# A change to a kernel

A Trainium2 kernel in raw Bass. Each change is traced through the code before it is run; then its result is given, and at the end why.

## The inputs

From the reference program:

~~~python
D_MODEL = 1024
BATCH = 1
SEQ = 512
DEPTH = 1
A_HEADS = 8
A_HEAD_DIM = 64
A_WIDTH = A_HEADS * A_HEAD_DIM
IDX_HEADS = 8
IDX_DIM = 32
INDEX_TOPK = 256
SPARSE_Q_BLOCK = 64
N_BUCKETS = 32
MAX_DISTANCE = 128
B_HEADS = 4
B_KEY_DIM = 64
B_VAL_DIM = 128
B_KEY_WIDTH = B_HEADS * B_KEY_DIM
B_WIDTH = B_HEADS * B_VAL_DIM
GATE_RANK = 16
GATE_TEMP = 16.0
GLA_CHUNK = 64
MIX_WIDTH = A_WIDTH + B_WIDTH
PROJ_SPLITS = (A_WIDTH, A_WIDTH, A_WIDTH,
               IDX_HEADS * IDX_DIM, IDX_DIM, IDX_HEADS,
               B_KEY_WIDTH, B_KEY_WIDTH, B_WIDTH,
               GATE_RANK, B_WIDTH)
PROJ_WIDTH = 3 * A_WIDTH + IDX_HEADS * IDX_DIM + IDX_DIM + IDX_HEADS + 2 * B_KEY_WIDTH + B_WIDTH + GATE_RANK + B_WIDTH
N_GROUPS = 4
EXPERTS_PER_GROUP = 8
N_EXPERTS = N_GROUPS * EXPERTS_PER_GROUP
EXPERT_TOPK = 2
D_EXPERT = 256
EPS = 1e-6
MLA_HEADS = 8
MLA_Q_LORA = 256
MLA_KV_LORA = 128
MLA_NOPE = 64
MLA_ROPE = 32
MLA_V = 64
MLA_QK = MLA_NOPE + MLA_ROPE
FOX_HEADS = 8
def setup_inputs(seed=0):
    out = dict(first_inputs(seed))
    for name, value in second_inputs(seed + 1).items():
        if name != "x":
            out[name + "_2"] = value
    return out
def setup_inputs(seed=0):
    import zlib
    import numpy as np
    out = dict(_drawn_inputs(seed))
    spreads = {}
    factors = {'q_norm_g': 5.814,
     'k_norm_g': 8.0,
     'gla_out_norm_g': 2.752,
     'b_router_group': 2.872,
     'b_router_expert': 6.195,
     'g_mix_norm_2': 6.075,
     'g_q_lat_2': 8.0,
     'g_kv_lat_2': 7.858,
     'g_final_2': 7.938,
     'g_ffn_norm_2': 4.161}
    for name, (base, spread) in spreads.items():
        noise = np.random.default_rng([zlib.crc32(name.encode()), seed]).standard_normal(out[name].shape)
        drawn = base * np.exp(spread * noise) if base else spread * noise
        out[name] = __import__('jax').numpy.asarray(drawn.astype(out[name].dtype))
    for name, factor in factors.items():
        out[name] = (out[name] * factor).astype(out[name].dtype)
    return out
~~~

## The kernel

This version passes the check below. Parts that the changes do not touch are left out, as marked.

~~~python
from contextlib import ExitStack
import numpy as np
import concourse.bass as bass
from concourse import mybir
F32 = mybir.dt.float32
I32 = mybir.dt.int32
BF16 = mybir.dt.bfloat16
F32R = mybir.dt.float32r
ALU = mybir.AluOpType
ACT = mybir.ActivationFunctionType
AX = mybir.AxisListType
P = 128
S = 512
T = S // P
D = 1024
KC = D // P
# ... lines 17 to 36 left out
    inv_freq = np.power(np.float32(10000.0), -np.arange(16, dtype=np.float32) / np.float32(16)).astype(np.float32)
# ... lines 38 to 40 left out
        self.sem, self.n, self.eng = sem, 0, None
# ... lines 42 to 51 left out
def bcast(ap, n):
    return ap.partition_broadcast(n)
def build_program(nc, *args, stop_after=None):
    names = _INS + list(_CONSTS)
    I = dict(zip(names, args[:len(names)]))
    out = args[len(names)]
    with ExitStack() as ctx:
        K = State()
        K.nc, K.I, K.out = nc, I, out
# ... lines 61 to 66 left out
        def sem(name):
            return ctx.enter_context(nc.semaphore(name))
        def dram(name, shape):
            return nc.dram_tensor(name, shape, F32, kind="Internal").ap()
        K.sb, K.dram = sb, dram
        K.big, K.big_parts = sb_and_parts("big", 18432)
        x_res, K.x_parts = sb_and_parts("x_res", T * D)
        K.x = x_res[:, :].rearrange("p (t d) -> p t d", t=T)
        K.hr = sb("h_rows", T * D)[:, :].rearrange("p (t d) -> p t d", t=T)
        ht, K.ht_parts = sb_and_parts("h_cols", T * D)
        K.ht = ht[:, :].rearrange("p (c s) -> p c s", c=KC)
        K.ht2 = K.ht.rearrange("p c s -> p (c s)")
        K.heads, K.heads_parts = sb_and_parts("heads", 10240)
        K.qt = K.heads[:, 0:4096].rearrange("p (h s) -> p h s", h=HEADS)
        K.kt = K.heads[:, 4096:8192].rearrange("p (h s) -> p h s", h=HEADS)
        K.v = K.heads[:, 8192:10240].rearrange("p (t d) -> p t d", t=T)
        K.keep = sb("keep_mask", T * S)[:, :].rearrange("p (t s) -> p t s", t=T)
        K.small = sb("small", 2048)
        junk, K.junk_parts = sb_and_parts("junk", 2 * D)
        K.junk = junk[:, :].rearrange("p (b d) -> p b d", b=2)
        K.spare, K.spare_parts = sb_and_parts("spare", 2 * D)
        K.mod_row = sb("mod_row", 512, parts=1)
        K.gain = sb("gain", D)
        K.shift = sb("shift", D)
        K.ident = sb("ident", P)
        K.tri = sb("tri_strict", P)
        K.tri_incl = sb("tri_incl", P)
        K.ones = sb("ones", P)
        K.iota = sb("iota", P)
        K.causal = sb("causal", S)
        K.token_id = sb("token_id", T)
        K.desc = sb("desc", 8)
        K.eps = sb("eps", 1)
        K.half_pi = sb("half_pi", 1)
        K.cond_cols = sb("cond", KC)
        K.bank = [ctx.enter_context(nc.psum_tensor(f"bank{i}", [P, 512], F32)) for i in range(8)]
        K.dve, K.act, K.pool = (Chain(sem(f"{n}_step")) for n in ("vector", "scalar", "pool"))
        K.slot = [K.big[:, 0:4096], K.big[:, 4096:8192]]
        K.scr = K.big[:, 8192:18432]
        K.w_in_slot = [sem("weights_in_slot0"), sem("weights_in_slot1")]
        K.products = sem("products_ready")
        K.row_sems = {tag: [sem(f"{tag}_{n}") for n in ("gathered_even", "gathered_odd", "scattered")]
                      for tag in ("moe1", "moe2")}
        K.over_sems = {tag: [sem(f"{tag}_over_{n}") for n in ("gathered", "scattered")] for tag in ("moe1", "moe2")}
        K.n_products = 0
        K.job_end = []
        K.jobs = []
        K.next_load = 0
        K.next_job = 0
        K.h_dram = dram("h_scratch", [S, D])
        K.acc_dram = dram("acc_scratch", [S, D])
        K.mod_dram = dram("mod_scratch", [6 * D])
        K.forget_dram = dram("forget_rows", [HEADS, S])
        K.bias_once = dram("bias_rows", [HEADS, BIAS_COLS])
        K.bias_dram = dram("bias_scratch", [P, HEADS, BIAS_COLS])
        list_jobs(K)
        K.fill_of = [16 * sum(len(job) for job in K.jobs[g % 2:g + 1:2]) for g in range(len(K.jobs))]
# ... lines 124 to 139 left out
    I = K.I
# ... lines 141 to 164 left out
def load_jobs(K, sp, n):
    for _ in range(n):
        g = K.next_load
        if g >= 2:
            sp.wait_ge(K.products, K.job_end[g - 2])
        for place, src in K.jobs[g]:
            sp.dma_start(place(K.slot[g % 2]), src).then_inc(K.w_in_slot[g % 2], 16)
        K.next_load += 1
# ... lines 173 to 177 left out
def product(K, mm):
    mm.then_inc(K.products, 1)
    K.n_products += 1
    return K.n_products
def end_job(K):
    K.job_end.append(K.n_products)
# ... lines 184 to 186 left out
    nc, I = K.nc, K.I
# ... lines 188 to 191 left out
    K.cond = K.cond_cols[:, :]
    craw = K.small[:, 24:24 + KC]
    K.rel = K.scr[0:N_BUCKETS, 7168:7168 + HEADS]
    K.hot = K.scr[0:N_BUCKETS, 7200:7200 + BIAS_COLS]
    bias_rows = K.scr[0:HEADS, 7840:7840 + BIAS_COLS]
    bias_in, bias_sb, bias_out = s("bias_arrived"), s("bias_rows_ready"), s("bias_stored")
    K.x_in, K.gain1_in, K.bias_out = x_in, gain_in, bias_out
# ... lines 199 to 284 left out
def mixers(K):
    nc, I = K.nc, K.I
    C, NCH = 64, S // 64
    s = K.sem
    taken, scored = s("mix_copied"), s("mix_scored")
    key_copies = s("mix_key_weights_copied")
    gate_w_in, vectors_in = s("gla_gate_weights_arrived"), s("mix_vectors_arrived")
# ... lines 292 to 297 left out
    K.bias_spread = s("bias_spread")
    K.bias_in = s("bias_matrix_arrived")
    iqT = K.heads[:, 0:1024].rearrange("p (j s) -> p j s", j=2)
    ikT = K.heads[:, 1024:1536]
# ... lines 302 to 308 stand in the diff
    gla_ss, gla_sd = K.small[:, 224:240], K.small[:, 240:256]
    K.gla_rs = gla_ss
    gains = K.small[:, 256:384].rearrange("p (n d) -> p n d", n=2)
    ss, sd, rs = K.small[:, 384:448], K.small[:, 448:512], K.small[:, 512:576]
# ... lines 313 to 316 left out
    K.rg = K.scr[:, 6144:8192].rearrange("p (t d) -> p t d", t=T)
# ... lines 318 to 323 left out
    K.q_pairs = K.heads[:, 0:2048].rearrange("p (i s) -> p i s", i=4)
# ... lines 325 to 331 stand in the diff
    mod_acc = [K.hr[:, b, 0:512] for b in range(2)]
    sq = K.hr[:, 2:4, 0:512]
    copies, unit_at, bank_user, mod_at = [], [], {}, []
# ... lines 335 to 337 left out
    loop_bank = lambda: 6 + len(copies) % 2
# ... lines 339 to 342 left out
    def taken_by(name):
        return taken, marks[name] + 1
    with nc.Block(no_gpsimd_drain=True) as block:
        @block.tensor
        def _(pe):
            def claim(bank):
                u = len(copies)
                if bank in bank_user:
                    pe.wait_ge(taken, bank_user[bank] + 1)
                bank_user[bank] = u
                return K.bank[bank]
            def finish(mm, name, *copy):
                marks[name] = len(copies)
                copies.append(copy)
                unit_at.append(product(K, mm))
            def unit(name, lhs_rhs, out_of, dest, bank=None, func=ACT.Copy, scale=1.0, bias=0.0):
                out = out_of(claim(len(copies) % 8 if bank is None else bank))
                for c, (lhsT, rhs) in enumerate(lhs_rhs):
                    mm = pe.matmul(out, lhsT, rhs, start=c == 0, stop=c == len(lhs_rhs) - 1)
                finish(mm, name, dest, out, func, scale, bias, None)
            def columns(name, w, c0, n, dest, scale=1.0):
                unit(name, [(w[:, c, c0:c0 + n], K.ht[:, c, :]) for c in range(KC)], lambda b: b[0:n, :], dest, scale=scale)
# ... lines 365 to 372 left out
            def mod_sum(bank=None):
                j = len(mod_at)
                pe.wait_ge(mod_used, 2 * j + 2)
                out = claim(len(copies) % 8 if bank is None else bank)[0:1, :]
                pe.matmul(out, K.ones[:, 0:1], mod_acc[j % 2], start=True, stop=False)
                mm = pe.matmul(out, K.ident[0:MODS, j:j + 1], mod_bias, start=False, stop=True)
                finish(mm, f"mod{j}", K.mod_row[0:1, :], out, ACT.Copy, 1.0, 0.0, j)
# ... lines 380 to 397 stand in the diff
                unit(f"score{i}", [(iqT[g:g + 32, h // 4, P * t:P * t + P], ikT[g:g + 32, 0:n])],
                     lambda b, n=n: b[:, 0:n], relu[:, i % 3, 0:n], func=ACT.Relu)
            pe.wait_ge(vectors_in, 64)
            w = chunked(take_job(K, pe), KC, 512)
            for j in range(2):
                mod_sum()
                columns(f"qb{j}", w, 128 * j, 128, qb[:, j, :])
# ... lines 405 to 484 left out
        def _(act):
            step = K.act.on(act)
            at = [0]
            def copy_until(name):
                while at[0] <= marks[name]:
                    u = at[0]
                    dest, src, func, scale, bias, mod = copies[u]
# ... lines 492 to 550 left out
        def _(dve):
# ... lines 552 to 608 left out
            def norm_rows(n):
# ... lines 610 to 616 left out
                if n == 1:
                    step(ins)
                    step(dve.tensor_tensor(gains[:, 0, :], gains[:, 0, :], gains[:, 1, :], ALU.mult))
# ... lines 620 to 625 stand in the diff
            step(dve.tensor_copy(K.keep[:, 0, 0:P], K.causal[:, S - P:S]))
            step(dve.memset(reset, 1.0))
            step(dve.memset(reset.rearrange("p (c s) -> p c s", s=C)[:, :, 0:1], 0.0))
            for i, (t, h) in enumerate(score_units):
                n = P * (t + 1)
                dve.wait_ge(*taken_by(f"score{i}"))
# ... lines 632 to 681 left out
        def _(pool):
# ... lines 683 to 700 left out
            for t in range(T):
                pool.wait_ge(*taken_by(f"rg{t}"))
# ... lines 703 to 705 left out
        def _(sp):
            def load_mod(first, end):
                for k in range(first, end):
                    j, half = divmod(k, 2)
                    if k >= 2:
                        sp.wait_ge(mod_used, k - 1)
# ... lines 712 to 718 stand in the diff
            sp.dma_start(gains[:, 0, :], bcast(I["q_norm_g"][0], P)).then_inc(vectors_in, 16)
            sp.dma_start(gains[:, 1, :], bcast(I["k_norm_g"][0], P)).then_inc(vectors_in, 16)
            sp.dma_start(mod_bias, I["b_mod_2"][0].rearrange("(j n) -> j n", j=MODS)).then_inc(vectors_in, 16)
            load_mod(2, 4)
            load_jobs(K, sp, 1)
            load_mod(4, 9)
            sp.wait_ge(K.bias_out, 16)
            sp.dma_start(K.bias_dram, bcast(K.bias_once, P)).then_inc(K.bias_spread, 16)
# ... lines 727 to 742 left out
def attention(K, tag, dim, out_col, bias=None, keep=None, loads=(), heads=None, rest=None, rows=None, sums=0, halves=0, pairs=1,
              forget=None):
    nc = K.nc
    s = K.sem
    maxed, expd, turned = s(f"{tag}_max_ready"), s(f"{tag}_probs_ready"), s(f"{tag}_turned_copied")
# ... lines 748 to 888 left out
    K.router_in, K.router_loads = K.sem("router1_weights_arrived"), 2
    K.router_w = chunked(K.small[:, 1408:1408 + 36 * KC], KC, 36)
    bias_rows = [a.rearrange("p (h s) -> p h s", h=4) for a in (K.junk.rearrange("p b d -> p (b d)"), K.spare[:, :])]
    def gate_rows(pool, part):
        step = K.pool.on(pool)
# ... lines 894 to 906 left out
        self.K, self.ring = K, ring
# ... lines 908 to 933 left out
    def products(self, pe, g, lhs_high, lhs_low, banks, before=None, lhs_ready=None):
        K, n, at = self.K, self.groups[g], []
# ... lines 936 to 963 left out
    K.turned_high = K.heads_parts[:, 0:4096].rearrange("p (c s) -> p c s", c=KC)
    low_halves = [a[:, :].rearrange("p (c s) -> p c s", c=KC // 2) for a in (K.junk_parts, K.spare_parts)]
    K.turned_low = [low_halves[c // (KC // 2)][:, c % (KC // 2), :] for c in range(KC)]
# ... lines 967 to 974 left out
        def columns(u):
            t, half = divmod(u, 2)
            return K.turned_high[:, 4 * half:4 * half + 4, P * t:P * t + P], low_halves[half][:, :, P * t:P * t + P]
# ... lines 978 to 994 left out
def output_and_ranks(K, tag, preload, m, width, router, gate=None, gate_ready=None, vectors=(), gain=None,
                     gain_ready=None, scale=None, shift=None, keep_rows=False, shared=None):
    nc, E = K.nc, m.E
    s = K.sem
    added, squares, std, normed, taken = (s(f"{tag}_{n}") for n in ("added", "squares", "std", "rows_normed", "columns_copied"))
    K.rows_stored, K.acc_set = s(f"{tag}_rows_stored"), s(f"{tag}_acc_set")
# ... lines 1001 to 1003 left out
    weights = SplitWeights(K, tag, [K.heads_parts[:, 4096 + 512 * k:4608 + 512 * k] for k in range(8)], [KC, KC])
# ... lines 1005 to 1008 left out
    with nc.Block(no_gpsimd_drain=True) as block:
# ... lines 1010 to 1076 left out
        def _(act):
# ... lines 1078 to 1083 left out
            def columns(t):
                for half in range(2):
                    act.wait_ge(K.products, at_turn[2 * t + half])
                    act.activation(K.ht[:, 4 * half:4 * half + 4, P * t:P * t + P],
                                   K.bank[half][:, :].rearrange("p (k s) -> p k s", k=4), ACT.Copy).then_inc(taken, 1)
# ... lines 1089 to 1186 left out
    K.gain2_in = K.sem("norm2_gain_arrived")
    K.moe1 = ExpertWeights(K, "moe1", K.I["w_exp_gate"], K.I["w_exp_up"], K.I["w_exp_down"])
    K.m1 = m = moe_buffers(K, 32)
# ... lines 1190 to 1211 left out
    m.E = experts
    m.table = flat[:, 0:8 * experts].rearrange("p (t e w) -> p t e w", t=T, w=2)
    m.rank, m.gate, m.chosen, m.work, m.work2 = (
        flat[:, 512 + 256 * n:512 + 256 * n + 4 * experts].rearrange("p (t e) -> p t e", t=T) for n in range(5))
# ... lines 1216 to 1227 left out
def hier_router(K, m):
    I, s = K.I, K.sem
# ... lines 1230 to 1236 left out
    def load(sp):
        sp.dma_start(m.bias[:, 0:4], bcast(I["b_router_group"][0], P)).then_inc(bias_in, 16)
        sp.dma_start(m.bias[:, 4:36], bcast(I["b_router_expert"][0], P)).then_inc(bias_in, 16)
# ... lines 1240 to 1249 left out
    def vector(dve, step, raw):
# ... lines 1251 to 1266 left out
        dve.tensor_tensor(e_exp, e_sel, m.top8[:, :, 6:7].broadcast_to([P, T, EG]), ALU.subtract).then_inc(exp_in, 1)
# ... lines 1268 to 1274 left out
        for dest, per_expert in ((m.gate, e_exp), (m.chosen, picked_e)):
            step(dve.tensor_tensor(dest.rearrange("p t (g e) -> p t g e", g=G),
# ... lines 1277 to 1283 stand in the diff
    ring2 = lambda a, n: a.rearrange("p (b n) -> p b n", b=2)
    xg, ys = ring2(f[:, 0:2048], 2), ring2(f[:, 4096:6144], 2)
# ... lines 1286 to 1288 left out
    idx = K.small[:, 1024:1030].bitcast(I32)
    gate = K.small[:, 1032:1038]
# ... lines 1291 to 1294 left out
    *gathered, scattered = K.row_sems[tag]
    xt_mm, xt_high_ready, xt_low_ready = s(f"{tag}_rows_turned"), s(f"{tag}_rows_high"), s(f"{tag}_rows_low")
    w_high, w_low, w_used = s(f"{tag}_weights_high"), s(f"{tag}_weights_low"), s(f"{tag}_weights_used")
    au_mm, silu_ready, hid_ready = s(f"{tag}_gate_up_product"), s(f"{tag}_silu_ready"), s(f"{tag}_hidden_ready")
# ... lines 1299 to 1316 left out
    with nc.Block(no_gpsimd_drain=True) as block:
# ... lines 1318 to 1381 left out
            def step(i, r, has, fills):
                if has(1):
                    for k in range(PARTS - 1):
                        low(i, r, k)
                if has(0):
                    b = r % 2
                    dve.wait_ge(silu_ready, i + 1)
                    if late(i, 2):
                        dve.wait_ge(ht_mm, i - 1)
                    dve.wait_ge(idx_ready, 2 * i + 2)
                    dve.scalar_tensor_tensor(out=hid[:, b, :], in0=silu[:, b, :], scalar=gate[:, r:r + 1],
                                             in1=b_au[b][:, FE:2 * FE], op0=ALU.mult, op1=ALU.mult).then_inc(hid_ready, 1)
                if has(1):
                    b = (r + 1) % 2
                    for half in range(2):
                        dve.wait_ge(xt_high_ready, 2 * i + (3 + half))
                        part = slice(512 * half, 512 * half + 512)
                        dve.tensor_tensor(xt_low[:, b, part], b_xt[half][:, :], xt_high[:, b, part].bitcast(F32),
                                          ALU.subtract).then_inc(xt_low_ready, 1)
                    low(i, r, PARTS - 1)
                if has(3):
                    if late(i, 3):
                        dve.wait_ge(scattered, 16 * (i - 2))
                    q = (r + 3) % 6
                    dve.wait_ge(list_mm, i + 4)
                    dve.tensor_scalar(idx[:, q:q + 1], b_list[:, 0:1], b_list[:, 1:2], float(NO_TOKEN), ALU.add,
                                      ALU.add).then_inc(idx_ready, 1)
                    dve.tensor_reduce(gate[:, q:q + 1], b_list[:, 2:5], AX.X, ALU.add).then_inc(idx_ready, 1)
                if has(4):
                    b = r % 2
                    if late(i, -2):
                        dve.wait_ge(list_mm, i + 3)
                    dve.tensor_tensor(onehot[:, b, :, :], K.iota[:, :].unsqueeze(1).broadcast_to([P, T, P]),
                                      m.rank[:, :, expert1(i + 4)].broadcast_to([P, T, P]),
                                      ALU.is_equal).then_inc(listed, 1)
                if has(-1):
                    b = (r - 1) % 2
                    dve.wait_ge(y_mm, i)
                    if late(i, 3):
                        dve.wait_ge(scattered, 16 * (i - 2))
                    dve.tensor_copy(ys[:, b, 0:512], b_y[0][:, :]).then_inc(y_dve, 1)
# ... lines 1423 to 1430 left out
            def step(i, r, has, fills):
                if has(-1):
                    b = (r - 1) % 2
                    act.wait_ge(ht_mm, i)
                    if late(i, 3):
                        act.wait_ge(y_mm, i - 2)
                    act.activation(hidt[:, b, :], b_ht[:, 0:FE], ACT.Copy).then_inc(ht_copied, 1)
                if has(1):
                    act.wait_ge(gu_in[(r + 1) % 3], fills(1) * 32)
                    for k in range(PARTS - 1):
                        high(i, r, k)
                if has(0):
                    b = r % 2
                    act.wait_ge(au_mm, i + 1)
                    if late(i, 2):
                        act.wait_ge(hid_ready, i - 1)
                    act.activation(silu[:, b, :], b_au[b][:, 0:FE], ACT.Silu).then_inc(silu_ready, 1)
                if has(1):
                    b = (r + 1) % 2
                    if late(i, 1):
                        act.wait_ge(au_mm, i)
                    for half in range(2):
                        act.wait_ge(xt_mm, 2 * i + (3 + half))
                        act.activation(xt_high[:, b, 512 * half:512 * half + 512], b_xt[half][:, :],
                                       ACT.Copy).then_inc(xt_high_ready, 1)
                    high(i, r, PARTS - 1)
                if has(-1):
                    b = (r - 1) % 2
                    act.wait_ge(y_mm, i)
                    if late(i, 3):
                        act.wait_ge(scattered, 16 * (i - 2))
                    act.activation(ys[:, b, 512:1024], b_y[1][:, :], ACT.Copy).then_inc(y_act, 1)
            all_steps(act, step)
        @block.gpsimd
        def _(pool):
# ... lines 1466 to 1469 left out
            def step(i, r, has, fills):
                if has(3):
                    b, q = (r + 3) % 2, (r + 3) % 6
                    pool.wait_ge(idx_ready, 2 * i + 8)
                    if late(i, -1):
                        pool.wait_ge(xt_mm, 2 * i + 4)
                    pool.sem_inc(row_dmas, 1)
                    pool.indirect_dma_start(out=xg[:, b, :], out_offset=None, in_=K.h_dram,
                                            in_offset=bass.IndirectOffsetOnAxis(idx[:, q:q + 1], 0),
                                            bounds_check=S - 1, oob_is_err=False).then_inc(gathered[b], 16)
                if has(-1):
                    b, q = (r - 1) % 2, (r - 1) % 6
                    pool.wait_ge(y_dve, i)
                    pool.wait_ge(y_act, i)
                    if late(i, 2):
                        pool.wait_ge(scattered, 16 * (i - 1))
                    pool.sem_inc(row_dmas, 1)
                    scatter_add(K, pool, ys[:, b, :], idx[:, q:q + 1]).then_inc(scattered, 16)
            all_steps(pool, step)
            pool.wait_ge(scattered, 16 * E)
        @block.sync
        def _(sp):
            def both(e, r):
                sp.wait_ge(au_mm, e - 2)
                weights.gate_up(sp, e, r % 3)
                if late(e, 4):
                    sp.wait_ge(y_mm, e - 3)
                    weights.down(sp, e - 1, (r - 1) % 3)
            loops = (E - 4) // 3
# ... lines 1499 to 1502 left out
            for e in range(4 + 3 * loops, E):
# ... lines 1504 to 1512 stand in the diff
    w_gate, w_up, w_down = w_gate[0], w_up[0], w_down[0]
# ... lines 1514 to 1517 left out
    idx, gate = K.small[:, 1024:1025].bitcast(I32), K.small[:, 1028:1029]
# ... lines 1519 to 1523 left out
    au_mm, silu_ready, hid_ready, ht_mm, ht_copied = s("gate_up"), s("silu"), s("hidden"), s("hid_turned"), s("hid_copied")
    y_mm, y_taken, gu_in, d_in = s("down"), s("y_taken"), s("gate_up_arrived"), s("down_arrived")
    gathered, scattered = K.over_sems[tag]
# ... lines 1527 to 1535 left out
    with nc.Block() as block:
# ... lines 1537 to 1599 left out
        def _(pool):
            def body(e, b, n):
# ... lines 1602 to 1608 left out
                scatter_add(K, pool, ys, idx).then_inc(scattered, 16)
                pool.wait_ge(scattered, 16 * n + 16)
            each(pool, body)
        @block.sync
        def _(sp):
            most = sp.value_load(m.most[0:1, :], min_val=0, max_val=S)
            with sp.If(most > P):
                with sp.Fori(0, E, 1) as e:
# ... lines 1617 to 1619 left out
                    sp.wait_ge(y_mm, NL * e + NL)
                    sp.sem_inc(experts_done, 1)
# ... lines 1622 to 1630 stand in the diff
        s = K.sem
        flat = K.keep.rearrange("p t s -> p (t s)")
        self.K, self.w_mod = K, K.I["w_mod_2"][0]
        self.w = [chunked(a, KC // 2, MOD) for a in (K.junk.rearrange("p b d -> p (b d)"), K.spare[:, :])]
        self.acc = [flat[:, MOD * n:MOD * n + MOD] for n in range(4)] + [K.gain[:, MOD * n:MOD * n + MOD] for n in range(2)]
        self.bias = K.shift[0:MODS, 0:MOD]
        self.arrived = (s("mod2_even_arrived"), s("mod2_odd_arrived"))
# ... lines 1638 to 1645 left out
    def load(self, sp, count):
        for n in range(self.n_loaded, self.n_loaded + count):
            j, half = self.half(n)
            if n >= 2:
                sp.wait_ge(self.used, n - 1)
            sp.dma_start(self.w[n % 2], self.w_mod[:, MOD * j:MOD * j + MOD].rearrange("(p c) n -> p c n", p=P)
                         [:, KC // 2 * half:KC // 2 * half + KC // 2, :]).then_inc(self.arrived[n % 2], 16)
        self.n_loaded += count
    def work(self, pool, count):
        K = self.K
        step = K.pool.on(pool)
# ... lines 1657 to 1675 left out
        K, n = self.K, self.n_summed
# ... lines 1677 to 1685 left out
    def copy(self, act):
        K, n = self.K, self.n_copied
# ... lines 1688 to 1690 left out
        act.activation(K.mod_row[0:1, :], K.bank[7][0:1, :], ACT.Copy).then_inc(self.copied, 1)
        self.n_copied += 1
    def store(self, sp, count):
        K = self.K
# ... lines 1695 to 1700 left out
def later_heads(K):
    nc, I = K.nc, K.I
    s = K.sem
    DIM, WIDTH = 96, 424
# ... lines 1705 to 1714 stand in the diff
    K.h_high, K.h_low = by_chunks(K.x_parts[:, :]), by_chunks(K.ht_parts[:, :])
    lat = scr[:, 3392:4240].rearrange("p (b n) -> p b n", b=2)
    q_rows = scr[:, 4240:7696].rearrange("p (t h d) -> p t h d", t=T, h=HEADS + 1)
# ... lines 1718 to 1729 stand in the diff
    sin, cos = by_t(small[:, 896:960]), by_t(small[:, 960:1024])
    rot = [small[:, 1152 + 144 * n:1296 + 144 * n].rearrange("p (h j) -> p h j", h=HEADS + 1) for n in range(2)]
    job = K.next_job
    weights = SplitWeights(K, "lat", [K.big_parts[:, 8192 + WIDTH * k:8192 + WIDTH * k + WIDTH] for k in range(KC)], [KC])
    weights.block(0, job, KC, WIDTH, width_used=WIDTH)
    K.rows2 = LaterRows(K)
    at_turn, at_lat, at_latT, at_q, at_kv, at_col, at_sum = [], [], [], [], [], [], []
    with nc.Block(no_gpsimd_drain=True) as block:
        @block.tensor
        def _(pe):
# ... lines 1740 to 1770 left out
            def up(t):
# ... lines 1772 to 1782 left out
                for half in range(2):
                    if t >= 1:
                        pe.wait_ge(rows_taken, 6 * t - 2 + 2 * half)
# ... lines 1786 to 1788 left out
            def turn_heads(t):
                pe.wait_ge(rotated, t + 1)
                pe.wait_ge(rows_taken, 6 * t + 6)
                if t == 0:
                    pe.wait_ge(h_low_ready, 2 * T)
                    pe.wait_ge(lat_squares, 2 * T)
                    pe.wait_ge(turned, T)
                for u in range(4):
                    if t >= 1:
                        pe.wait_ge(columns[u % 2], 2 * t - 1 + u // 2)
                    for k in range(4):
                        h = 4 * (u % 2) + k
# ... lines 1801 to 1806 stand in the diff
            w_q, w_kv = slot[:, 0:1536].rearrange("p (c n) -> p c n", c=2), slot[:, 1536:2560]
# ... lines 1808 to 1819 left out
            end_job(K)
            turn_latent(2)
            up(1)
# ... lines 1823 to 1840 stand in the diff
                eng.wait_ge(K.products, at_col[4 * t + u])
                copy(place[0:DIM, 4 * which:4 * which + 4, P * t:P * t + P],
                     K.bank[2 + u][0:DIM, :].rearrange("p (h s) -> p h s", h=4)).then_inc(columns[which], 1)
        @block.scalar
        def _(act):
            step = K.act.on(act)
            def statistics(t):
# ... lines 1848 to 1850 left out
                act.activation(sd[:, t:t + 1], ss[:, t:t + 1], ACT.Sqrt, scale=1.0 / D, bias=K.eps[:, 0:1]).then_inc(std, 1)
# ... lines 1852 to 1873 left out
            def rows(t):
                for half in range(2):
                    act.wait_ge(K.products, at_q[2 * t + half])
                    act.activation(q_rows[:, t, 4 * half:4 * half + 4, :],
                                   K.bank[6 + half][:, 0:384].rearrange("p (h d) -> p h d", h=4), ACT.Copy,
                                   scale=DIM ** -0.5).then_inc(rows_taken, 1)
                for half in range(2):
# ... lines 1881 to 1883 left out
                    act.activation(K.v[:, t, 256 * half:256 * half + 256].rearrange("p (h d) -> p h d", h=4),
                                   kv[:, :, 64:128], ACT.Copy).then_inc(rows_taken, 1)
            def sines():
                act.wait_ge(sin_in, 1)
                act.activation(sin, by_t(r), ACT.Sin).then_inc(sin_out, 1)
                step(act.activation(turns, r, ACT.Abs))
                act.activation(cos, by_t(turns), ACT.Sin, scale=-1.0, bias=K.half_pi[:, 0:1]).then_inc(sin_out, 1)
            def log_forget():
                act.wait_ge(lat_normed, 2 * T)
                step(act.activation(ftmp, fl, ACT.Abs))
                step(act.activation(ftmp, ftmp, ACT.Exp, scale=-1.0))
                act.activation(ftmp, ftmp, ACT.Ln, bias=K.ones[:, 0:1]).then_inc(lat_std, 1)
            def head_columns(t):
                copy_columns(act, lambda o, i: act.activation(o, i, ACT.Copy), 0, t)
            weights.high(act, 0)
            for t in range(T):
# ... lines 1900 to 1905 stand in the diff
            turned_latent(0)
            high(3)
            latent(2)
# ... lines 1909 to 1915 stand in the diff
            log_forget()
# ... lines 1917 to 1922 left out
            act.wait_ge(columns[0], 2 * T)
        @block.vector
        def _(dve):
# ... lines 1926 to 1932 left out
            def low(t):
                for half in range(2):
                    dve.wait_ge(h_high_ready, 2 * t + half + 1)
                    part = (slice(None), slice(4 * half, 4 * half + 4), slice(P * t, P * t + P))
                    dve.tensor_tensor(K.h_low[part], K.bank[2 * (t % 2) + half][:, :].rearrange("p (k s) -> p k s", k=4),
# ... lines 1938 to 1945 stand in the diff
                step(dve.reciprocal(lat_rs[:, t, :], lat_sd[:, t, :]))
                for n, (part, gain) in enumerate(((slice(0, 256), gq), (slice(256, 384), gkv))):
                    dve.scalar_tensor_tensor(out=lat[:, b, part], in0=lat[:, b, part], scalar=lat_rs[:, t, n:n + 1], in1=gain,
                                             op0=ALU.mult, op1=ALU.mult).then_inc(lat_normed, 1)
            def angles():
                step(dve.tensor_copy(pos, pos_i))
                step(dve.tensor_tensor(by_t(ang), pos.unsqueeze(2).broadcast_to([P, T, 16]),
                                       freq.unsqueeze(1).broadcast_to([P, T, 16]), ALU.mult))
                step(dve.tensor_scalar(turns, ang, 1.0 / TWO_PI, None, ALU.mult))
                step(dve.tensor_scalar(turns, turns, ROUNDER, None, ALU.add))
                step(dve.tensor_scalar(turns, turns, -ROUNDER, None, ALU.add))
                step(dve.scalar_tensor_tensor(out=r, in0=turns, scalar=-PI_PARTS[0], in1=ang, op0=ALU.mult, op1=ALU.add))
                step(dve.scalar_tensor_tensor(out=r, in0=turns, scalar=-PI_PARTS[1], in1=r, op0=ALU.mult, op1=ALU.add))
                step(dve.scalar_tensor_tensor(out=r, in0=turns, scalar=-PI_PARTS[2], in1=r, op0=ALU.mult, op1=ALU.add))
                dve.tensor_scalar(r, r, -3.1415925, 3.1415925, ALU.max, ALU.min).then_inc(sin_in, 1)
            def turn_positions(t):
                if t == 0:
                    dve.wait_ge(sin_out, 2)
                dve.wait_ge(rows_taken, 6 * t + 2)
                x1, x2 = q_rows[:, t, :, 64:80], q_rows[:, t, :, 80:96]
                c, n = (a[:, t, :].unsqueeze(1).broadcast_to([P, HEADS + 1, 16]) for a in (cos, sin))
                rotate(step, dve, x1, x2, c, n, x1, x2, rot)
                dve.tensor_copy(k_rows[:, t % 2, :, 64:96],
                                q_rows[:, t, HEADS:HEADS + 1, 64:96].broadcast_to([P, HEADS, 32])).then_inc(rotated, 1)
            def head_columns(t):
                copy_columns(dve, dve.tensor_copy, 1, t)
            dve.scalar_tensor_tensor(out=K.gain[:, :], in0=K.hr[:, T - 1, :], scalar=1.0, in1=K.gain[:, :], op0=ALU.add,
                                     op1=ALU.mult).then_inc(rows_ready, 1)
            step(dve.memset(K.half_pi[:, :], TWO_PI / 4))
            weights.low(dve, 0)
            dve.wait_ge(rows_ready, 1)
# ... lines 1977 to 2004 stand in the diff
            K.rows2.work(pool, 4)
        @block.sync
        def _(sp):
            for t in range(T):
# ... lines 2009 to 2020 stand in the diff
            K.rows2.load(sp, 1)
            load_jobs(K, sp, 1)
            K.rows2.load(sp, 2)
            load_jobs(K, sp, 1)
            K.rows2.load(sp, 1)
# ... lines 2026 to 2035 left out
def fox_heads(K):
    nc = K.nc
    taken = K.sem("fox_taken")
    rows_stored, K.forget_in = K.sem("fox_forget_stored"), K.sem("fox_forget_arrived")
    q_rows, k_rows = (K.scr[:, a:a + 2048].rearrange("p (t d) -> p t d", t=T) for a in (0, 2048))
    K.pair_rows = (q_rows, k_rows)
    forget_rows = K.shift[0:HEADS, 512:1024]
    K.forget_wide = [a.rearrange("p (h s) -> p h s", h=4) for a in (K.junk.rearrange("p b d -> p (b d)"), K.spare[:, :])]
    at, at_forget = [], []
    weights = SplitWeights(K, "fox", [K.big_parts[:, 12800 + 512 * k:13312 + 512 * k] for k in range(8)], [KC] * 3)
    for n in range(3):
        weights.block(n, K.next_job + n, KC, 512)
    with nc.Block(no_gpsimd_drain=True) as block:
        @block.tensor
        def _(pe):
# ... lines 2051 to 2053 left out
            for n in range(3):
                def before(t):
# ... lines 2056 to 2114 left out
def fox_attention(K):
    fox_heads(K)
    pairs_to_columns(K)
    K.router_in, K.router_loads = K.sem("router2_weights_arrived"), 1
    K.router_w = chunked(K.small[:, 1408:1408 + 64 * KC], KC, 64)
    attention(K, "fox", 64, 512, rows=K.rows2, sums=2, pairs=2, heads=(pair(K.q_pairs), pair(K.k_pairs)),
              forget=lambda h: K.forget_wide[h // 4][:, h % 4, :],
              loads=[(K.router_w, row_blocks(K.I, "w_router_2", 0, 64), K.router_in)])
def merge(K):
# ... lines 2124 to 2158 left out
    weights = SplitWeights(K, "mrg", ring, [4 if what else KC for _, _, what in groups])
# ... lines 2160 to 2166 left out
    with nc.Block(no_gpsimd_drain=True) as block:
        @block.tensor
        def _(pe):
            for g, (half, n, what) in enumerate(groups):
                def before(t):
# ... lines 2172 to 2222 left out
    output_and_ranks(K, "out2", K.moe2, m, 64, grouped_router(K, m), gate=K.gain, gate_ready=(K.gate_in, 16),
                     gain=K.norm4_gain, gain_ready=(K.norm4_in, 48), scale=K.norm4_scale, shift=K.shift[:, :],
# ... lines 2225 to 2229 left out
def grouped_router(K, m):
# ... lines 2231 to 2241 left out
    def load(sp):
        sp.dma_start(m.bias, bcast(I["b_router_2"][0], P)).then_inc(bias_in, 16)
# ... lines 2244 to 2292 left out
    def load(sp):
        for n, name in enumerate(("w_sh_gate_2", "w_sh_up_2")):
            sp.dma_start(w_gate_up[:, :, FE * n:FE * n + FE], row_blocks(K.I, name, 0, FE)).then_inc(gate_up_in, 16)
# ... lines 2296 to 2400 left out
def kernel(**inputs):
# ... lines 2402 to 2406 left out
    for name in _INS + list(_CONSTS):
        a = np.ascontiguousarray(inputs[name] if name in inputs else constants[name])
        arrays[f"in_{name}_dram"] = a
        args.append(nc.dram_tensor(f"in_{name}_dram", a.shape, mybir.dt.from_np(a.dtype), kind="ExternalInput").ap())
    for i, (shape, dtype) in enumerate(_OUTS):
        args.append(nc.dram_tensor(f"out_{i}_dram", shape, mybir.dt.from_np(np.dtype(dtype)), kind="ExternalOutput").ap())
# ... lines 2413 to 2415 left out
~~~

## The check

Each version is built for the chip and then run in the instruction-level simulator with its race detector on. The run must end, and the outputs must be finite and agree with the reference within bounds. A version can fail by a data race, a semaphore race, a deadlock, NaN or inf, wrong values, a read of memory that it has not written, or a refusal by the build. The simulator fills memory that was never written with NaN and refuses most reads of bytes that still belong to an earlier tile. The race detector takes semaphore waits and drains, with what follows from them, as order. Queue order serves between TensorE's matmuls and transposes, except in the row-tile case below; on another engine it does not order a compute instruction's write after an earlier compute instruction's read, whatever the distance. It also counts as data races, when nothing orders them, two engines on one PSUM bank and 32-partition quadrant, reads included; two matmuls from different row tiles of one tiling mode into one bank and quadrant; and two Pool instructions in which different Q7 cores both read or both write the same 16 partitions, the cores being counted from each operand's start partition. A wait on an engine's compute instruction covers its earlier compute instructions. Most reads of SBUF or PSUM bytes last written under another tensor's name are refused, padding included.

## Change 1, to the kernel above

~~~diff
--- before.py
+++ after.py
@@ -302,7 +302,7 @@
     relu = K.hr[:, 0:3, 512:1024]
     iw = K.small[:, 32:64].rearrange("p (t h) -> p t h", t=T)
     top8 = K.small[:, 64:72]
-    glr = K.small[0:16, 1024:1536]
+    low_rank = K.small[0:24, 1024:1536]
     key4 = chunked(K.small[:, 1024:2048], KC, 128)
     gate_b, gla_g = K.small[:, 72:74], K.small[:, 80:208]
     el = K.small[:, 208:224].rearrange("p (j c) -> p j c", j=2)
@@ -325,7 +325,7 @@
     K.k_pairs = K.heads[:, 2048:4096].rearrange("p (i s) -> p i s", i=4)
     reset = K.gain[:, 0:512]
     masked = K.gain[:, 512:768].rearrange("p (o j s) -> p o j s", o=2, j=2)
-    w2 = K.gain[0:16, 768:1024]
+    w2 = K.gain[0:24, 768:1024]
     state = K.shift[:, 0:512].rearrange("p (b j v) -> p b j v", b=2, j=2)
     mod_bias = K.shift[0:MODS, 512:1024]
     mod_w = [chunked(w, KC // 2, MOD) for w in (K.junk.rearrange("p b d -> p (b d)"), K.spare[:, :])]
@@ -380,18 +380,19 @@
                 mod_at.append(K.n_products)
             w = chunked(take_job(K, pe), KC, INDEXER)
             columns("iq0", w, 0, 128, iqT[:, 0, :], scale=32 ** -0.5)
+            pe.wait_ge(key_copies, 2)
+            unit("ik", [(key4[:, c, :], K.ht[:, c, :]) for c in range(KC)], lambda b: b[:, :], ikT)
+            columns("low_rank", w, 288, 24, low_rank)
             columns("iq1", w, 128, 128, iqT[:, 1, :], scale=32 ** -0.5)
-            pe.wait_ge(key_copies, 1)
-            unit("ik", [(key4[:, c, :], K.ht[:, c, :]) for c in range(KC)], lambda b: b[:, :], ikT)
-            columns("glr", w, 296, 16, glr)
+            end_job(K)
+            pe.wait_ge(*taken_by("low_rank"))
+            out = claim(len(copies) % 8)
             for t in range(T):
-                unit(f"iw{t}", [(K.ht[:, c, P * t:P * t + P], w[:, c, 288:296]) for c in range(KC)], lambda b: b[:, 0:8],
-                     iw[:, t, :], scale=8 ** -0.5)
-            end_job(K)
+                mm = pe.transpose(out[:, 24 * t:24 * t + 24], low_rank[:, P * t:P * t + P], K.ident[0:24, 0:24])
+            finish(mm, "iw", iw, out[:, 0:96].rearrange("p (t n) -> p t n", t=T)[:, :, 0:8], ACT.Copy, 8 ** -0.5, 0.0, None)
             pe.wait_ge(gate_w_in, 32)
-            pe.wait_ge(*taken_by("glr"))
             for j in range(2):
-                unit(f"gate{j}", [(w2[:, P * j:P * j + P], glr)], lambda b: b[:, :], z[:, j, :], func=ACT.Identity,
+                unit(f"gate{j}", [(w2[:, P * j:P * j + P], low_rank)], lambda b: b[:, :], z[:, j, :], func=ACT.Identity,
                      bias=gate_b[:, j:j + 1])
             for i, (t, h) in enumerate(score_units):
                 g, n = 32 * (h % 4), P * (t + 1)
@@ -620,6 +621,7 @@
                     ins = dve.tensor_tensor(rows, rows, gains[:, 0, :].unsqueeze(1).broadcast_to([P, 32, 64]), ALU.mult)
                 ins.then_inc(normed, 1)
             dve.wait_ge(K.w_in_slot[0], K.fill_of[0])
+            dve.memset(w2[0:8, :], 0.0).then_inc(key_copies, 1)
             dve.tensor_copy(key4.rearrange("p c (r n) -> p c r n", r=4),
                             chunked(K.slot[0], KC, INDEXER)[:, :, 256:288].unsqueeze(2).broadcast_to([P, KC, 4, 32])
                             ).then_inc(key_copies, 1)
@@ -712,7 +714,7 @@
                     sp.dma_start(mod_w[k % 2], I["w_mod_2"][0][:, MOD * j:MOD * j + MOD].rearrange(
                         "(p c) n -> p c n", p=P)[:, KC // 2 * half:KC // 2 * half + KC // 2, :]).then_inc(mod_in[k % 2], 16)
             load_mod(0, 2)
-            sp.dma_start(w2, I["gla_gate_w2"][0]).then_inc(gate_w_in, 16)
+            sp.dma_start(w2[8:24, :], I["gla_gate_w2"][0]).then_inc(gate_w_in, 16)
             sp.dma_start(gate_b, I["gla_gate_b"][0].rearrange("(j p) -> p j", p=P),
                          allow_slow_non_contiguous=True).then_inc(gate_w_in, 16)
             sp.dma_start(gla_g, bcast(I["gla_out_norm_g"][0], P)).then_inc(vectors_in, 16)
@@ -1277,7 +1279,7 @@
                                    picked_g.unsqueeze(3).broadcast_to([P, T, G, EG]),
                                    per_expert.unsqueeze(2).broadcast_to([P, T, G, EG]), ALU.mult))
     return load, vectors, scalar, vector
-def experts_stage(K, tag, m, weights, init, next_jobs=0):
+def experts_stage(K, tag, m, weights, init, next_vectors=None):
     nc, E = K.nc, m.E
     s = K.sem
     f = K.heads
@@ -1504,9 +1506,11 @@
                 both(e, e)
             sp.wait_ge(y_mm, E - 3)
             weights.down(sp, E - 1, (E - 1) % 3)
-            if next_jobs:
-                sp.wait_ge(au_mm, E)
-                load_jobs(K, sp, next_jobs)
+            if next_vectors:
+                vectors_in, n = next_vectors(sp)
+                sp.wait_ge(scattered, 16 * E)
+                load_jobs(K, sp, 1)
+                sp.wait_ge(vectors_in, n)
 def overflow_stage(K, tag, m, w_gate, w_up, w_down):
     nc, E = K.nc, m.E
     s = lambda n: K.sem(f"{tag}_over_{n}")
@@ -1622,9 +1626,24 @@
 def scatter_add(K, pool, rows, at):
     return pool.indirect_dma_start(out=K.acc_dram, out_offset=bass.IndirectOffsetOnAxis(at, 0), in_=rows, in_offset=None,
                                    bounds_check=S - 1, oob_is_err=False, compute_op=ALU.add)
+def latent_vectors(K):
+    I, small = K.I, K.small
+    arrived = K.sem("lat_vectors_arrived")
+    K.gq, K.gkv, K.b_forget = small[:, 0:256], small[:, 256:384], small[:, 384:392]
+    K.pos_i, K.freq = small[:, 512:516].bitcast(I32), small[:, 520:536]
+    def load(sp):
+        sp.dma_start(K.gq, bcast(I["g_q_lat_2"][0], P)).then_inc(arrived, 16)
+        sp.dma_start(K.gkv, bcast(I["g_kv_lat_2"][0], P)).then_inc(arrived, 16)
+        sp.dma_start(K.b_forget, bcast(I["b_forget_2"][0], P)).then_inc(arrived, 16)
+        sp.dma_start(K.freq, bcast(I["inv_freq"], P)).then_inc(arrived, 16)
+        sp.dma_start(K.pos_i, I["positions_2"][0].rearrange("(t p) -> p t", p=P),
+                     allow_slow_non_contiguous=True).then_inc(arrived, 16)
+        return arrived, 16 * 5
+    return load
 def first_experts(K):
     m, I = K.m1, K.I
-    experts_stage(K, "moe1", m, K.moe1, [(K.rows_stored, 16 * T), (K.acc_set, 16 * T)], next_jobs=2)
+    experts_stage(K, "moe1", m, K.moe1, [(K.rows_stored, 16 * T), (K.acc_set, 16 * T)],
+                  next_vectors=latent_vectors(K))
     overflow_stage(K, "moe1", m, I["w_exp_gate"], I["w_exp_up"], I["w_exp_down"])
 class LaterRows:
     def __init__(self, K):
@@ -1705,10 +1724,10 @@
     x_in = [s(f"norm3_x_tile{t}_arrived") for t in range(T)]
     squares, std, rows_ready = s("norm3_squares"), s("norm3_std"), s("norm3_gain_and_rows_ready")
     h_high_ready, h_low_ready = s("h2_high"), s("h2_low")
-    vec_in, sin_in, sin_out = s("lat_vectors_arrived"), s("lat_angles_ready"), s("lat_sines_ready")
+    sin_in, sin_out = s("lat_angles_ready"), s("lat_sines_ready")
     lat_taken, lat_squares, lat_std = s("lat_taken"), s("lat_squares"), s("lat_std_and_log")
-    lat_normed, turned = s("lat_normed"), s("lat_turned_copied")
-    rows_taken, rotated = s("up_taken"), s("up_rotated_and_logf")
+    lat_normed, turned = s("lat_normed_and_logf"), s("lat_turned_copied")
+    rows_taken, rotated = s("up_taken"), s("up_rotated")
     columns = (s("mla_columns_act"), s("mla_columns_dve"))
     small, scr = K.small, K.scr
     by_chunks = lambda a: a.rearrange("p (c s) -> p c s", c=KC)
@@ -1718,12 +1737,11 @@
     k_rows = scr[:, 7696:9232].rearrange("p (b h d) -> p b h d", b=2, h=HEADS)
     latT = scr[:, 9232:10000].rearrange("p (b c s) -> p b c s", b=2, c=3)
     square_out = scr[:, 4240:8336].rearrange("p (t d) -> p t d", t=T)
-    gq, gkv, b_forget = small[:, 0:256], small[:, 256:384], small[:, 384:392]
+    gq, gkv, b_forget = K.gq, K.gkv, K.b_forget
     lat_ss, lat_sd, lat_rs = (small[:, a:a + 8].rearrange("p (t n) -> p t n", t=T) for a in (392, 400, 408))
     fl, ftmp = (small[:, a:a + 32].rearrange("p (t h) -> p t h", t=T) for a in (416, 448))
     K.forget = small[:, 480:512].rearrange("p (t h) -> p t h", t=T)
-    pos_i, pos = small[:, 512:516].bitcast(I32), small[:, 516:520]
-    freq = small[:, 520:536]
+    pos_i, pos, freq = K.pos_i, small[:, 516:520], K.freq
     ss, sd, rs = (small[:, a:a + 4] for a in (536, 540, 544))
     ang, turns, r = (small[:, a:a + 64] for a in (704, 768, 832))
     by_t = lambda a: a.rearrange("p (t j) -> p t j", t=T)
@@ -1801,6 +1819,13 @@
                         src = q_rows[:, t, h, :] if u < 2 else k_rows[:, t % 2, h, :]
                         mm = pe.transpose(K.bank[2 + u][0:DIM, P * k:P * k + P], src, K.ident[:, :])
                     at_col.append(product(K, mm))
+            def forget_sums():
+                pe.wait_ge(lat_normed, 2 * T + 1)
+                for t in range(T):
+                    for before in range(t + 1):
+                        mm = pe.matmul(K.bank[7][:, 384 + 8 * t:392 + 8 * t], (K.tri_incl if before == t else K.ones)[:, :],
+                                       fl[:, before, :], start=before == 0, stop=before == t)
+                at_sum.append(product(K, mm))
             K.next_job += 1
             w_up_in = (K.w_in_slot[K.next_job % 2], K.fill_of[K.next_job])
             slot = K.slot[K.next_job % 2]
@@ -1823,18 +1848,13 @@
             turn_latent(3)
             turn_heads(0)
             up(2)
+            forget_sums()
             turn_heads(1)
             up(3)
             end_job(K)
             K.next_job += 1
             turn_heads(2)
             turn_heads(3)
-            pe.wait_ge(rotated, T + 1)
-            for t in range(T):
-                for before in range(t + 1):
-                    mm = pe.matmul(K.bank[0][:, 8 * t:8 * t + 8], (K.tri_incl if before == t else K.ones)[:, :],
-                                   fl[:, before, :], start=before == 0, stop=before == t)
-            at_sum.append(product(K, mm))
         def copy_columns(eng, copy, which, t):
             for n, place in enumerate((K.qt, K.kt)):
                 u = 2 * n + which
@@ -1900,6 +1920,7 @@
                 statistics(t)
             high(0)
             high(1)
+            sines()
             latent(0)
             high(2)
             latent(1)
@@ -1909,7 +1930,6 @@
             turned_latent(1)
             rows(0)
             latent(3)
-            sines()
             turned_latent(2)
             rows(1)
             turned_latent(3)
@@ -1938,8 +1958,6 @@
                                       K.h_high[part].bitcast(F32), ALU.subtract).then_inc(h_low_ready, 1)
             def norm_latent(t):
                 b = t % 2
-                if t == 0:
-                    dve.wait_ge(vec_in, 16 * 5)
                 dve.wait_ge(lat_taken, 2 * t + 2)
                 dve.tensor_tensor(fl[:, t, :], lat[:, b, 416:424], b_forget, ALU.add)
                 dve.wait_ge(lat_std, t + 1)
@@ -1977,28 +1995,28 @@
             norm(0)
             norm(1)
             low(0)
+            angles()
             norm(2)
             low(1)
             norm_latent(0)
             norm(3)
             low(2)
             norm_latent(1)
-            angles()
             low(3)
             norm_latent(2)
             norm_latent(3)
             turn_positions(0)
+            turn_positions(1)
+            dve.wait_ge(lat_std, T + 1)
+            dve.scalar_tensor_tensor(out=fl, in0=fl, scalar=0.0, in1=ftmp, op0=ALU.min, op1=ALU.subtract).then_inc(lat_normed, 1)
             head_columns(0)
-            turn_positions(1)
+            turn_positions(2)
             head_columns(1)
-            turn_positions(2)
+            turn_positions(3)
             head_columns(2)
-            turn_positions(3)
-            dve.wait_ge(lat_std, T + 1)
-            dve.scalar_tensor_tensor(out=fl, in0=fl, scalar=0.0, in1=ftmp, op0=ALU.min, op1=ALU.subtract).then_inc(rotated, 1)
+            dve.wait_ge(K.products, at_sum[0])
+            step(dve.tensor_copy(K.forget, K.bank[7][:, 384:416].rearrange("p (t h) -> p t h", t=T)))
             head_columns(3)
-            dve.wait_ge(K.products, at_sum[0])
-            step(dve.tensor_copy(K.forget, K.bank[0][:, 0:32].rearrange("p (t h) -> p t h", t=T)))
             dve.wait_ge(columns[1], 2 * T)
         @block.gpsimd
         def _(pool):
@@ -2009,12 +2027,7 @@
                 if t == T - 1:
                     sp.wait_ge(rows_ready, 1)
                 sp.dma_start(K.hr[:, t, :], K.acc_dram[P * t:P * t + P, :]).then_inc(x_in[t], 16)
-            sp.dma_start(gq, bcast(I["g_q_lat_2"][0], P)).then_inc(vec_in, 16)
-            sp.dma_start(gkv, bcast(I["g_kv_lat_2"][0], P)).then_inc(vec_in, 16)
-            sp.dma_start(b_forget, bcast(I["b_forget_2"][0], P)).then_inc(vec_in, 16)
-            sp.dma_start(freq, bcast(I["inv_freq"], P)).then_inc(vec_in, 16)
-            sp.dma_start(pos_i, I["positions_2"][0].rearrange("(t p) -> p t", p=P),
-                         allow_slow_non_contiguous=True).then_inc(vec_in, 16)
+            load_jobs(K, sp, 1)
             K.rows2.load(sp, 2)
             sp.wait_ge(rows_ready, T + 1)
             K.rows2.load_bias(sp)
~~~

### Trace

1. Hunks in order.
 - Mixers: `glr` becomes `low_rank = K.small[0:24, 1024:1536]`; `w2` grows to 24 partitions of `K.gain[..., 768:1024]`.
 - PE order becomes iq0, ik, low_rank, iq1. Four `iw{t}` units become one unit of four transposes. The `key_copies` wait goes from 1 to 2. `end_job` moves earlier.
 - DVE: a memset of `w2[0:8]`. SP: the `w2` DMA goes to rows 8:24.
 - `experts_stage`: `next_jobs=2` becomes `next_vectors`, with one job loaded after `scattered`.
 - New `latent_vectors`: five DMAs into `K.small` columns 0:392, 512:516 and 520:536.
 - `later_heads`: `vec_in` and its wait go. `angles` and `sines` move earlier. The forget sums move from bank 0, at the end, to bank 7 columns 384:416 after `up(2)`. The `fl` update signals `lat_normed`. The DVE order changes, and SP loads one job early.

2. Does the 24-row product give the same gate? Columns 288:296 are the old iw columns and 296:312 the old glr columns. Rows 0:8 of `low_rank` are iw and rows 8:24 are glr. `w2[0:8]` is zero and `w2[8:24]` is the weight, so the iw rows add nothing. Writers: the memset is DVE's first `key_copies` increment and the key copy the second; PE waits for 2. The DMA is covered by `gate_w_in` 32. The memset and DMA touch disjoint partitions. Closed by `pe.wait_ge(key_copies, 2)`.

3. `low_rank` overlays `key4` (columns 1024:2048). Can ACT's copy overwrite `key4` while ik reads it? The low_rank unit follows ik on PE, and ACT copies only after its product count, which covers ik. Closed.

4. The iw unit: unit numbers are iq0=0, ik=1, low_rank=2, iq1=3, iw=4. `pe.wait_ge(*taken_by("low_rank"))` waits for `taken` 3, reached by ACT without anything later from PE. Each transpose has input [24,128], identity [24,24] and output [128,24] at columns 0, 24, 48, 72, all fp32. The Trainium skill's PSUM page says `first_mm` clears bits and not data, so four single writes in one bank stand. The copy reads [P,4,8] into `iw` with scale 8^-0.5, as before. Gate's read of `low_rank` follows the same wait. `claim` guards the shifted bank numbers through `bank_user`. ACT's copies are in unit order, so a reader that waits for `score{i}` is after iw. Lines 492-550 and 632-681, which may name units, are left out.

5. Early `end_job`: the last PE use of the slot is iq1 and the DVE read of the slot precedes ik by `key_copies`. The count recorded covers both.

6. `experts_stage` tail: SP waits for `scattered` 16*E before the one load. The last scatter follows `y_dve` and `y_act` of the last expert, hence its `y_mm` and `au_mm`, so this is at least as strong as `au_mm` E. Pool ends on the same wait, so no cycle. The five DMAs go out before that wait. Printed users of `K.small` in this block are idx 1024:1030 and gate 1032:1038, disjoint from 0:536. `m.most` and other moe buffers sit partly in left-out lines 1216-1227; nothing printed places them in 0:536.

7. The removed `vec_in` wait: SP waits `sp.wait_ge(vectors_in, n)` with n=80 inside the earlier block, and later_heads is a later block. DVE's reads of `gq`, `pos_i` and `freq` come after. The second job load is g+1, with `job_end[g-1]` already recorded; both slots were free at the former, earlier place.

8. `angles` after `low(0)` and `sines` after `high(1)`: DVE needs `high(0)` for `low(0)`; ACT needs norm(0) and norm(1) turned for high(0), high(1). Both precede. `turns` is rewritten by ACT only after `sin_in`, the last DVE user. `half_pi` is an earlier DVE write, covered by `sin_in`. No cycle.

9. The `fl` path: DVE waits for `lat_std` T+1=5, from `log_forget`, which waits for `lat_normed` 8, so DVE's own `fl` writes are done. The ninth `lat_normed` is the only further increment. `forget_sums` waits for 2T+1=9. DVE issues it after `turn_positions(1)`, which needs rows_taken 8, from `rows(1)`; PE has issued `up(1)` before. `log_forget` is after `turned_latent(3)`, whose PE work precedes `turn_heads(0)`. No deadlock.

10. k_rows: `turn_positions(2)` writes buffer 0 after `head_columns(0)`, which waited for `at_col` of u=3 for tile 0, its last read. `turn_positions(3)` likewise follows `head_columns(1)`. Closed.

11. Bank 7: who else uses it around the sums? `rows(t)` reads `K.bank[6 + half][:, 0:384]`, so ACT reads bank 7 for half 1, after `at_q[2 * t + half]`. PE now runs up(2), then `forget_sums`, then turn_heads(1). `up(2)` waits printed for the kv part are rows_taken 10 and 12, which end tile 1. The ACT read of tile 2's second q half is the increment to 14. Does anything make PE wait for 14 before the sums?
 `forget_sums` has only `pe.wait_ge(lat_normed, 2 * T + 1)`. That ninth increment depends on rows_taken 8 and on `log_forget`. On ACT the printed run is rows(0), latent(3), turned_latent(2), rows(1), turned_latent(3), log_forget(); `rows(2)` can only stand after these. So no chain leads from ACT's tile 2 read to PE's write.
 ACT may be reading bank 7 columns 0:384 on all four quadrants while PE writes columns 384:416. Different columns do not help: the Trainium skill's PSUM page says to guard by bank and quadrant, and that a TensorE write against a ScalarE read collides even at disjoint columns.

12. The other end of bank 7: DVE's copy of 384:416 comes after `head_columns(2)`, which needs turn_heads(2), after up(3), so PE's q writes for tile 3 are past. `turn_positions(3)` waits for rows_taken 20, so ACT's tile 3 q reads are past too. That side closes; the start flags of up(3) clear bits, not the sums' data.

13. Weighing: the mixers, the vector loads and the earlier sines close on printed waits. The unclosed one is `forget_sums` writing bank 7 directly after up(2), with no wait on `rows_taken` 14. The detector works by order and not by time, so it is reported whichever comes first. Values would probably be sound in the simulator otherwise. The forecast is a PSUM bank conflict between PE and ACT, a data race.

Verdict before the run: it fails with a data race (chance of passing: 10 in 100).

### Result

The version failed with a data race.

~~~text
PsumBankConflict: PSUM bank conflict (core 0): Activation READ(bank7) and the earlier PE WRITE(bank7) both use PSUM bank 7, partitions 0-31, and nothing orders them: the earlier instruction is PE instruction #2510 and engine Activation is only synchronized with PE instructions through #2500.
Prior Instruction I-6713 :  PE Matmult out=[dt.float32@bank7_set+408:[[512, 128], [1, 8]]] in=[dt.float32@small_set+424:[[2048, 128], [1, 8]], dt.float32@ones_set:[[128, 128], [1, 128]]] start_tensor_calc=False stop_tensor_calc=False tile_size=(128, 128) tile_position=(0, 0) 
Current Instruction I-6914 : ACT Activation wait:S[products_ready]>=289 out=[dt.float32@big_set+14544:[[18432, 128], [1, 384]]] in=[dt.float32@bank7_set:[[512, 128], [1, 384]], 0, 0.10206207261596575, 0] func=ActivationFunctionType.Copy  update:S[up_taken]++1
~~~

## Trying a fix

Step 11 found this: PE's write at bank 7 column 408 is the `t = 3` sum. The Activation read writes `big_set+14544`, which is 8192 + 4240 + 2 * 864 + 384: tile 2, second q half. Its increment is `rows_taken` 14; PE lacks that wait.

~~~diff
--- before.py
+++ after.py
@@ -1822,4 +1822,5 @@
             def forget_sums():
                 pe.wait_ge(lat_normed, 2 * T + 1)
+                pe.wait_ge(rows_taken, 14)
                 for t in range(T):
                     for before in range(t + 1):
@@ -1849,6 +1850,6 @@
             turn_heads(0)
             up(2)
+            turn_heads(1)
             forget_sums()
-            turn_heads(1)
             up(3)
             end_job(K)
~~~

The wait puts ACT's tile 2 read before the sums. Just ahead of `up(3)` it asks only for what that call's own bank 7 write needs, so a cycle is unlikely even if the left-out ACT lines put `head_columns(1)` before `rows(2)`. DVE's copy still follows `up(3)` and count 20. The remaining risk is a later fault in a part the first run never reached. Chance of passing: 86 in 100.

The patched version passed the check.

The run confirms that with count 14 waited for, `forget_sums` in bank 7 is ordered and nothing deadlocks; the patched version was not run on a chip. The patch cures the fault. It gives up the place before `turn_heads(1)`, and no run tested the wait without that move, so the move is not proven necessary. The forecast's claims about `up(3)` and `rows(2)` rested on left-out lines.

## Why change 1 failed

Two engines may not touch one PSUM bank in the same 32 partitions without order. Before the change the sums stood in bank 0 after `turn_heads(3)`, whose `rows_taken` wait, 6·3 + 6 = 24, covered all of ACT's row copies.

The rule is the check's. The Trainium skill's PSUM page adds that a TensorE write against a ScalarE read collides even at disjoint columns, raising `PSUM_COLLISION` with wrong read data, so a chip run that overlaps the two is harmed (not run).

The trace in hindsight. Step 11 decided it and holds: it named the pair and the missing count before the run. Steps 4, 6 and 11 leaned on left-out lines: unit users, `m.most` and the place of `rows(2)`. For the last, the message confirms that nothing orders that read with the sums. The patched version passes with the mixers, vector loads and earlier sines unchanged, which settles the other two doubts for the simulator only. No second fault was named.

To carry over. When a small product is moved into a PSUM bank whose other columns another engine still evacuates, find for each of that engine's reads of the bank that shares a 32-partition quadrant with the product a chain of waits or drains that puts it wholly before the product or wholly after it; disjoint columns, or a wait on an instruction of that engine that comes before the read, do not supply that order.
